# A change to a kernel

A Trainium2 kernel in Tile for eight cores. Each change is traced through the code before it is run; then its result is given, and at the end why.

## The inputs

From the reference program:

~~~python
D_MODEL = 1024
BATCH = 1
SEQ = 512
DEPTH = 2
GRID_W = 64
CTX_LEN = 256
N_MIXERS = 2
BLOCK = 128
WINDOW = 128
HEAD_DIM = 64
A_HEADS = D_MODEL // HEAD_DIM
A_KV_HEADS = max(1, A_HEADS // 8)
B_HEADS = D_MODEL // (2 * HEAD_DIM)
D_FF = 4 * D_MODEL
N_MOD = 6
ROPE_BASE = 10000.0
LN_EPS = 1e-5
SUBLN_EPS = 1e-5
NEG_INF = -1e30
DEEPNORM_ALPHA = (2 * DEPTH) ** 0.25
DEEPNORM_BETA = (8 * DEPTH) ** -0.25
N_A_LAYERS = (DEPTH + 1) // 2
N_B_LAYERS = DEPTH // 2
kernel_name = 'hybrid_swa_sink_diffattn_dit_block'
_drawn_inputs = setup_float32
def setup_float32(seed: int = 0) -> dict:
    key = jax.random.key(0)
    ks = jax.random.split(key, 32)
    D = D_MODEL
    f32 = jnp.float32
    def nrm(k, shape, fan_in, gain=1.0):
        return jax.random.normal(k, shape, f32) * (gain * fan_in ** -0.5)
    def small(k, shape, s):
        return jax.random.normal(k, shape, f32) * s
    return {
        'x': jax.random.normal(ks[0], (BATCH, SEQ, D), f32),
        'c': jax.random.normal(ks[1], (BATCH, D), f32),
        'ctx': jax.random.normal(ks[2], (BATCH, CTX_LEN, D), f32),
        'c_ctx': jax.random.normal(ks[3], (D,), f32),
        'w_ada': nrm(ks[4], (DEPTH, D, N_MOD * D), D, 0.5),
        'b_ada': small(ks[5], (DEPTH, N_MOD * D), 0.02),
        'ln1_g': 1.0 + small(ks[6], (DEPTH, D), 0.05),
        'ln1_b': small(ks[7], (DEPTH, D), 0.02),
        'ln2_g': 1.0 + small(ks[8], (DEPTH, D), 0.05),
        'ln2_b': small(ks[9], (DEPTH, D), 0.02),
        'a_wq': nrm(ks[10], (N_A_LAYERS, D, A_HEADS * HEAD_DIM), D),
        'a_wk': nrm(ks[11], (N_A_LAYERS, D, A_KV_HEADS * HEAD_DIM), D),
        'a_wv': nrm(ks[12], (N_A_LAYERS, D, A_KV_HEADS * HEAD_DIM), D),
        'a_wo': nrm(ks[13], (N_A_LAYERS, A_HEADS * HEAD_DIM, D), A_HEADS * HEAD_DIM, DEEPNORM_BETA),
        'a_sink': small(ks[14], (N_A_LAYERS, A_HEADS), 1.0),
        'b_wq': nrm(ks[15], (N_B_LAYERS, D, B_HEADS * 2 * HEAD_DIM), D),
        'b_wk': nrm(ks[16], (N_B_LAYERS, D, B_HEADS * 2 * HEAD_DIM), D),
        'b_wv': nrm(ks[17], (N_B_LAYERS, D, B_HEADS * 2 * HEAD_DIM), D),
        'b_wo': nrm(ks[18], (N_B_LAYERS, B_HEADS * 2 * HEAD_DIM, D), B_HEADS * 2 * HEAD_DIM, DEEPNORM_BETA),
        'b_lq1': small(ks[19], (N_B_LAYERS, HEAD_DIM), 0.1),
        'b_lk1': small(ks[20], (N_B_LAYERS, HEAD_DIM), 0.1),
        'b_lq2': small(ks[21], (N_B_LAYERS, HEAD_DIM), 0.1),
        'b_lk2': small(ks[22], (N_B_LAYERS, HEAD_DIM), 0.1),
        'b_subln_g': 1.0 + small(ks[23], (N_B_LAYERS, 2 * HEAD_DIM), 0.05),
        'mlp_w1': nrm(ks[24], (DEPTH, D, D_FF), D),
        'mlp_w2': nrm(ks[25], (DEPTH, D_FF, D), D_FF, DEEPNORM_BETA),
    }
def setup_float32(seed=0):
    import zlib
    import numpy as np
    out = dict(_drawn_inputs(seed))
    spreads = {}
    factors = {'ctx': 2.971,
     'b_ada': 3.228,
     'a_wq': 5.559,
     'a_wk': 5.555,
     'a_sink': 8.0,
     'b_lq1': 8.0,
     'b_lk1': 8.0,
     'b_lq2': 8.0,
     'b_lk2': 8.0,
     'b_subln_g': 8.0}
    for name, (base, spread) in spreads.items():
        noise = np.random.default_rng([zlib.crc32(name.encode()), seed]).standard_normal(out[name].shape)
        drawn = base * np.exp(spread * noise) if base else spread * noise
        out[name] = __import__('jax').numpy.asarray(drawn.astype(out[name].dtype))
    for name, factor in factors.items():
        out[name] = (out[name] * factor).astype(out[name].dtype)
    return out
def setup_inputs():
    return {k: jnp.asarray(v).astype(jnp.bfloat16) for k, v in setup_float32(0).items()}
~~~

## The kernel

This version passes the check below. Parts that the changes do not touch are left out, as marked.

~~~python
import math
import ml_dtypes
import numpy as np
import concourse.bass as bass
from concourse import mybir
from concourse.libnrt import (
    PhysicalAddress,
    get_dma_mask_from_physical,
    logical_to_physical_core_id,
)
BF = mybir.dt.bfloat16
F32 = mybir.dt.float32
ALU = mybir.AluOpType
ACT = mybir.ActivationFunctionType
AX = mybir.AxisListType
# ... lines 16 to 21 left out
KT = 8
TX = 64
TC = 32
T = TX + TC
# ... lines 26 to 33 left out
def _core_table():
# ... lines 35 to 41 left out
    for r in range(8):
        ws = 128 * (r // 4)
        win = slice(ws, ws + 384)
        own = slice(64 * r, 64 * r + 64)
# ... lines 46 to 75 left out
def kernel(tc, ins, outs):
    nc = tc.nc
    ins = {k: v[tuple(slice(None) for _ in v.shape)] for k, v in ins.items()}
    out = outs[0]
    core_tab = nc.inline_tensor(_core_table(), name="core_tab")
    shared_tab = nc.inline_tensor(_shared_table(), name="shared_tab")
    sink_tab = nc.inline_tensor(_sink_table(), name="sink_tab")
    with (
# ... lines 84 to 86 left out
        tc.psum_pool(name="pm", bufs=4) as pm,
        tc.psum_pool(name="pS", bufs=2) as pS,
    ):
        phase0 = tc.sbuf_pool(name="p0", bufs=1)
        p0 = phase0.__enter__()
        pid = nc.sync.partition_id()
        def mm_bank():
            return pm.tile([128, 512], F32, name="mm")
        def mm_bank_bf():
            return pm.tile([128, 1024], BF, name="mmb", tag="mm")
        c2 = p0.tile([128, 2], BF, name="c2")
# ... lines 98 to 134 stand in the diff
                ins_.ins,
                dep.ins.name,
                mybir.DependencyInfo(mybir.DependencyClass.Sync, mybir.DependencyReason.DATA),
                reason="load order",
            )
        def stream(dst, src, gate=None):
            d = nc.sync.dma_start(out=dst, in_=src)
            if len(issued) >= 4:
                after(d, issued[-4])
            if gate is not None:
                after(d, gate)
            issued.append(d)
        def load_w(src, gate=None):
            w = wp.tile([128, KT, 1024], BF, name="w", tag="w")
            v = src.rearrange("(k p) n -> p k n", p=128)
# ... lines 150 to 213 stand in the diff
            return vT[:, 16 * i + 8 * l : 16 * i + 8 * l + 8]
        xT = p0.tile([128, KT, 640], BF, name="xT")
        oT = p0.tile([128, KT, T], BF, name="oTown")
        def transpose_rows(src, dst, n, eng):
            ps = mm_bank_bf()
            v = ps[:, 0 : 8 * n].rearrange("p (k t) -> p k t", k=8)
            for k in range(8):
                nc.tensor.transpose(v[:, k, :], src[:, k * 128 : k * 128 + 128], ident[0:n, 0:n])
            if eng == 0:
                nc.vector.tensor_copy(dst, v)
            else:
                nc.scalar.copy(dst, v)
        for t in range(2):
            transpose_rows(xr_c[:, t, :], xT[:, :, t * 128 : t * 128 + 128], 128, t % 2)
# ... lines 228 to 240 stand in the diff
        for t in range(2):
            nc.vector.tensor_tensor(out=lp[:, t], in0=lqk[:, 2 * t], in1=lqk[:, 2 * t + 1], op=ALU.mult)
        nc.vector.tensor_reduce(out=ls[:], in_=lp[:], axis=AX.X, op=ALU.add)
        nc.scalar.activation(out=ls[:], in_=ls[:], func=ACT.Exp)
        nc.vector.tensor_tensor(out=nlam[:], in0=ls[:, 1:2], in1=ls[:, 0:1], op=ALU.subtract)
        nc.vector.tensor_scalar(out=nlam[:], in0=nlam[:], scalar1=-LAM_INIT, scalar2=None, op0=ALU.add)
        A0 = p0.tile([128, 8, 2], F32, name="A0")
        nc.vector.tensor_scalar(out=A0[:], in0=mod(0, 1), scalar1=1.0, scalar2=None, op0=ALU.add)
        sh0 = mod(0, 0)
        hT = xT
        hO = p0.tile([128, KT, T], BF, name="hO")
        def modulate(dst, src, k, j, eng=None):
            (eng or nc.vector).tensor_scalar(
                out=dst, in0=src, scalar1=A0[:, k, j : j + 1], scalar2=sh0[:, k, j : j + 1], op0=ALU.mult, op1=ALU.add
            )
# ... lines 256 to 263 stand in the diff
        kT = p0.tile([128, 640], BF, name="kT")
        ps_c, ps_w = mm_bank(), mm_bank()
        for k in range(KT):
            nc.tensor.matmul(ps_c[:, 0:256], wkv[:, 0, k, :], hT[:, k, 0:256], start=k == 0, stop=k == KT - 1)
            nc.tensor.matmul(ps_w[:, 0:384], wkv[:, 0, k, :], hT[:, k, 256:640], start=k == 0, stop=k == KT - 1)
        kraw = p0.tile([128, 384], BF, name="kraw")
        nc.vector.tensor_copy(kT[:, 0:256], ps_c[:, 0:256])
        nc.vector.tensor_copy(kraw[:], ps_w[:, 0:384])
        ps = mm_bank()
        nc.tensor.matmul(ps[:, 0:384], perm, kraw[:], start=True, stop=True)
        krs = p0.tile([128, 384], BF, name="krs")
        nc.vector.tensor_tensor(out=krs[:], in0=ps[:, 0:384], in1=sinw, op=ALU.mult)
        nc.vector.tensor_tensor(out=kraw[:], in0=kraw[:], in1=cosw, op=ALU.mult)
        nc.vector.tensor_tensor(out=kT[:, 256:640], in0=kraw[:], in1=krs[:], op=ALU.add)
        kX = p0.tile([128, 640], BF, name="kX")
        for lo, hi in ((0, 256), (256, 640)):
# ... lines 280 to 299 stand in the diff
            nc.tensor.matmul(v, perm, raw, start=True, stop=True)
            rs = wk.tile([128, 8, ncol], BF, name="rs")
            rc = wk.tile([128, 8, ncol], BF, name="rc")
            cb = coso.unsqueeze(1).to_broadcast([128, 8, ncol])
            sbb = sino.unsqueeze(1).to_broadcast([128, 8, ncol])
            nc.vector.tensor_tensor(out=rs[:], in0=v, in1=sbb, op=ALU.mult)
            nc.vector.tensor_tensor(out=rc[:], in0=raw, in1=cb, op=ALU.mult)
            nc.vector.tensor_tensor(out=dst, in0=rs[:], in1=rc[:], op=ALU.add)
        qraw = p0.tile([128, 8, TX], BF, name="qraw")
        qx = p0.tile([128, 8, TX], BF, name="qx")
        qc = p0.tile([128, 8, TC], BF, name="qc")
        for b in range(2):
            ps = mm_bank()
            v = ps[:, 0:384].rearrange("p (i t) -> p i t", i=4)
            for i in range(4):
                ii = 4 * b + i
# ... lines 316 to 386 stand in the diff
            nc.gpsimd.tensor_copy(t[:, :, 2:3], v2[:, :, 1:2])
            return t
        def bc(v3, n3):
            return v3[:, :, 0:n3].unsqueeze(3).to_broadcast([128, 8, n3, 32])
        def ln_affine(name, gl, bl, sc, sh, tn):
            A = sb.tile([128, 8, 2], F32, name=name + "A")
            B = sb.tile([128, 8, 2], F32, name=name + "B")
            nc.gpsimd.tensor_scalar(out=A[:], in0=sc, scalar1=1.0, scalar2=None, op0=ALU.add)
            nc.gpsimd.tensor_tensor(out=B[:], in0=A[:], in1=bl.unsqueeze(2).to_broadcast([128, 8, 2]), op=ALU.mult)
            nc.gpsimd.tensor_tensor(out=B[:], in0=B[:], in1=sh, op=ALU.add)
            nc.gpsimd.tensor_tensor(out=A[:], in0=A[:], in1=gl.unsqueeze(2).to_broadcast([128, 8, 2]), op=ALU.mult)
# ... lines 398 to 405 left out
        def res_affine(name, gl, bl):
            A = sb.tile([128, 8, 1], F32, name=name + "A")
            B = sb.tile([128, 8, 1], F32, name=name + "B")
            nc.gpsimd.tensor_scalar(out=A[:, :, 0], in0=gl, scalar1=ALPHA, scalar2=None, op0=ALU.mult)
            nc.gpsimd.tensor_scalar(out=B[:, :, 0], in0=bl, scalar1=ALPHA, scalar2=None, op0=ALU.mult)
            return A, B
        def add_residual(banks, gate3, xa, y, t):
            tmp = wk.tile([128, 8, t], F32, name="artmp")
            for b in range(2):
# ... lines 415 to 421 stand in the diff
                in0=banks[b][:, 0 : 4 * t].rearrange("p (m a u) -> p m a u", m=4, u=32),
                in1=bc(gate3, t // 32)[:, 4 * b : 4 * b + 4],
                op=ALU.mult,
            )
        def layer_norm_n(y, t):
            ps = mm_bank()
            for a in range(2):
                for k in range(KT):
                    nc.tensor.matmul(
                        ps[0:t, 2 * a : 2 + a], y[:, k, a, :], avg[:, 0 : 2 - a], start=k == 0, stop=k == KT - 1
                    )
            s = wk.tile([128, 4], F32, name="lns")
            rstd = wk.tile([128, 1], F32, name="lnr")
            nc.vector.tensor_copy(s[0:t, 0:2], ps[0:t, 0:2])
            nc.vector.tensor_scalar(out=s[0:t, 2:3], in0=ps[0:t, 2:3], scalar1=EPS, scalar2=None, op0=ALU.add)
# ... lines 437 to 443 stand in the diff
            )
            nc.vector.tensor_scalar(
                out=dg[0:t, 1],
                in0=ident[0:t, 0:t],
                scalar1=rstd[0:t, :],
                scalar2=s[0:t, 1:2],
                op0=ALU.mult,
                op1=ALU.mult,
            )
            pb = mm_bank()
# ... lines 454 to 474 left out
        def send(cc, dst, src, slot, sem):
            inc = 0
            for arm in tc.SwitchCoreId([POOL], n=128):
# ... lines 478 to 481 left out
                cc.remote_dma(dst, src, remote_sem=sem, pid=pa.pnc, routing_id=pa.rid, dma_engine_mask=mask_)
            return inc
        def proj(w_of, rhs, t):
            banks = [mm_bank(), mm_bank()]
            for b in range(2):
                for m in range(4):
                    mm = 4 * b + m
                    for k in range(KT):
                        nc.tensor.matmul(
                            banks[b][:, m * t : (m + 1) * t],
                            w_of[:, k, mm * 128 : mm * 128 + 128],
                            rhs[:, k, :],
                            start=k == 0,
# ... lines 495 to 501 stand in the diff
            own = None
            with tc.collective(replica_groups=GROUPS, shared_outs=[h2[:], rcv[:]], sems=7) as cc:
                pinc = cc.remote_sem_update_broadcast(cc.sems[6]).ins.remote_sem_inc()
                incs = [send(cc, h2[:, s], h2[:, 0], s, cc.sems[s - 1]) for s in (1, 2, 3)]
                for s in range(4):
                    if s:
                        cc.wait_inc(cc.sems[s - 1], incs[s - 1], acquire=[h2[:, s]])
                    for f4 in range(2):
                        ps = mm_bank()
# ... lines 511 to 517 stand in the diff
                                    start=k == 0,
                                    stop=k == KT - 1,
                                )
                        r = wk.tile([128, 4 * t], BF, name="relu", bufs=2)
                        nc.scalar.activation(out=r[:], in_=ps[:, 0 : 4 * t], func=ACT.Relu)
                        nc.vector.tensor_tensor(
                            out=u[:, s, f4 * 4 : f4 * 4 + 4, :].rearrange("p f t -> p (f t)"),
                            in0=r[:],
# ... lines 526 to 531 stand in the diff
                    if s:
                        for b in range(2):
                            gated(snd[:, s - 1, 4 * b : 4 * b + 4], banks, gate3, b, t)
                        rincs.append(send(cc, rcv[:, s - 1], snd[:, s - 1], s, cc.sems[2 + s]))
                    else:
                        own = banks
                for s in (1, 2, 3):
                    cc.wait_inc(cc.sems[2 + s], rincs[s - 1], acquire=[rcv[:, s - 1]])
                cc.wait_inc(cc.sems[6], pinc, acquire=[rcv[:]])
            for s in range(3):
                nc.vector.tensor_tensor(out=acc, in0=acc, in1=rcv[:, s], op=ALU.add)
            return own
# ... lines 544 to 548 left out
        g2 = tri(mod(0, 5), "g2_0")
        banks = proj(wo0, attT, T)
        y = sb.tile([128, 8, 2, T], BF, name="y0", tag="y", bufs=2)
        add_residual(banks, g1, xa[:], y, T)
        phase0.__exit__(None, None, None)
        phase1 = tc.sbuf_pool(name="p1", bufs=1, reuse_waits="tile")
        p1 = phase1.__enter__()
        n = layer_norm_n(y, T)
        h2 = p1.tile([128, 4, 8, T], BF, name="h2_0", tag="h2")
# ... lines 558 to 566 stand in the diff
        h1 = p1.tile([128, 8, T], BF, name="h1")
        affine(h1[:], n, A2, B2, T)
        xa2 = p1.tile([128, 8, TX], BF, name="xa2")
        nx = p1.tile([128, 8, TX], BF, name="nx")
        nc.gpsimd.tensor_copy(nx[:], n[:, :, 0:TX])
        affine1(xa2[:], nx, R2[0], R2[1], TX, nc.gpsimd)
        def alltoall(dst, src):
            with tc.collective(replica_groups=GROUPS, shared_outs=[dst], sems=1) as cc:
                inc = cc.remote_dma_broadcast_einops(dst, src, remote_sem=cc.sems[0], rearrange="R p S f -> S p R f")
                cc.wait_inc(cc.sems[0], inc, acquire=[dst])
# ... lines 577 to 579 left out
        banks = proj(wk1, h1, T)
# ... lines 581 to 588 left out
        for b in range(2):
            ps = mm_bank()
            for k in range(KT):
                nc.tensor.matmul(
                    ps[0:96, :], h1[:, k, :], wv1[:, k, 512 * b : 512 * b + 512], start=k == 0, stop=k == KT - 1
                )
            nc.scalar.copy(v1s[:, 4 * b : 4 * b + 4, :].rearrange("p s e -> p (s e)"), ps[0:96, :])
        alltoall(v1[:], v1s[:])
        q1raw = p1.tile([128, 8, TX], BF, name="q1raw")
        q1s = p1.tile([128, 8, TX], BF, name="q1s")
# ... lines 599 to 606 stand in the diff
        a1s = p1.tile([128, 8, TX], BF, name="a1s")
        a1 = p1.tile([128, 8, TX], BF, name="a1")
        q1f = q1[:].rearrange("p r t -> p (r t)")
# ... lines 610 to 631 stand in the diff
                    out=P[:].rearrange("p (a b) -> p a b", a=2),
# ... lines 633 to 649 stand in the diff
                ptv = pt[0:96, :].rearrange("p (r q) -> p r q", r=4)
                for r in range(4):
                    rr = 4 * hf + r
                    for t in range(2):
                        nc.tensor.matmul(
                            ptv[:, r, :], Ps[t][:, rr * 96 : rr * 96 + 96], dg[:, t], start=t == 0, stop=t == 1
                        )
                (nc.vector.tensor_copy if hf else nc.scalar.copy)(AT[:, 4 * hf : 4 * hf + 4, :], ptv)
# ... lines 658 to 671 stand in the diff
                out=a1s[:, 2 * b : 2 * b + 2, :].rearrange("p r t -> p (r t)"),
                in0=pt[:, 0:128],
                scalar1=sg[:],
# ... lines 675 to 680 stand in the diff
        R1 = res_affine("l1s", lnv(0, 1), lnv(1, 1))
        g2 = tri(mod(1, 5), "g2_1")
        banks = proj(wo1, a1, TX)
        y = sb.tile([128, 8, 2, TX], BF, name="y3", tag="y", bufs=2)
        add_residual(banks, g1, xa2[:], y, TX)
        n = layer_norm_n(y, TX)
        h2 = p1.tile([128, 4, 8, TX], BF, name="h2_1", tag="h2")
        affine(h2[:, 0], n, A1, B1, TX)
        xa3 = p1.tile([128, 8, TX], BF, name="xa3")
        affine1(xa3[:], n, R1[0], R1[1], TX, nc.gpsimd)
        own = mlp(1, h2, w1b, w2b, g2, xa3[:], TX)
# ... lines 692 to 700 left out
        pt = mm_bank_bf()
# ... lines 702 to 706 left out
        with tc.collective(replica_groups=GROUPS, shared_outs=[full[:]], sems=1) as cc:
            inc = cc.remote_dma_broadcast_einops(full[:], fr[:], remote_sem=cc.sems[0], repeat="R p f -> S p R f")
# ... lines 709 to 711 left out
~~~

## The check

Each version is built for the chip and then run in the instruction-level simulator with its race detector on. The run must end, and the outputs must be finite and agree with the reference within bounds. A version can fail by a data race, a semaphore race, a deadlock, NaN or inf, wrong values, a read of memory that it has not written, or a refusal by the build. The simulator fills memory that was never written with NaN and refuses most reads of bytes that still belong to an earlier tile. Tile gives a tile its slot at its first write; tiles of one tag take their slots in the order in which the code first writes them, while other ready work may be reordered; a deadlock over slots is found when the kernel is built.

## Change 1, to the kernel above

~~~diff
--- before.py
+++ after.py
@@ -98,37 +98,45 @@
         nc.scalar.dma_start(out=c2[:, 0:1], in_=ins["c"].rearrange("o p -> p o"), allow_slow_non_contiguous=True)
         nc.scalar.dma_start(out=c2[:, 1:2], in_=ins["c_ctx"].unsqueeze(1), allow_slow_non_contiguous=True)
         ada = [wp.tile([128, 6144], BF, name="ada0", tag="w")]
-        mhalf = sb.tile([128, T], F32, name="mhalf")
+        nc.sync.dma_start(out=ada[0][:, 0:2048], in_=ins["w_ada"][0, :, 0:2048])
+        vr = p0.tile([128, 2, 128], BF, name="vr")
+        tab = sb.tile([128, 640], BF, name="tab")
+        ident, avg, perm, swap, ones = (tab[:, 128 * i : 128 * i + 128] for i in range(5))
+        nc.scalar.dma_start(out=tab[:], in_=shared_tab[:, :])
+        nc.scalar.dma_start(out=vr[0:96, 0, :], in_=ins["b_ada"].rearrange("l (r p) -> (l r) p", p=128))
+        mhalf = sb.tile([128, 1], F32, name="mhalf")
         nc.vector.memset(mhalf[:], -0.5)
-        nc.sync.dma_start(out=ada[0][:, 0:2048], in_=ins["w_ada"][0, :, 0:2048])
-        tab = sb.tile([128, 640], BF, name="tab")
-        nc.scalar.dma_start(out=tab[:], in_=shared_tab[:, :])
-        ident, avg, perm, swap, ones = (tab[:, 128 * i : 128 * i + 128] for i in range(5))
+        cf = p0.tile([128, 2], F32, name="cf")
+        ce = p0.tile([128, 2], F32, name="ce")
+        scb = sb.tile([128, 2], BF, name="scb")
+        nc.vector.tensor_scalar(out=ce[:], in0=c2[:], scalar1=-80.0, scalar2=None, op0=ALU.max)
+        nc.scalar.activation(out=ce[:], in_=ce[:], func=ACT.Exp, scale=-1.0)
+        nc.vector.tensor_scalar(out=ce[:], in0=ce[:], scalar1=1.0, scalar2=None, op0=ALU.add)
+        nc.vector.reciprocal(out=cf[:], in_=ce[:])
+        nc.vector.tensor_tensor(out=scb[:], in0=cf[:], in1=c2[:], op=ALU.mult)
         xr = wp.tile([128, 6, 1024], BF, name="xr", tag="w")
         xr_c, xr_w, xr_o = xr[:, 0:2], xr[:, 2:5], xr[:, 5]
         nc.sync.dma_start(out=xr_c, in_=ins["ctx"][0].rearrange("(t p) d -> p t d", p=128))
         nc.sync.dma_start(
             out=xr_w, in_=ins["x"][0, bass.ds((pid // 4) * 128, 384), :].rearrange("(t p) d -> p t d", p=128)
         )
+        wkv = p0.tile([128, 2, KT, 128], BF, name="wkv")
+        nc.sync.dma_start(out=wkv[:, 0], in_=ins["a_wk"][0].rearrange("(k p) n -> p k n", p=128))
         nc.sync.dma_start(out=xr_o[0:64, :], in_=ins["x"][0, bass.ds(pid * 64, 64), :])
         nc.sync.dma_start(out=xr_o[64:96, :], in_=ins["ctx"][0, bass.ds(pid * 32, 32), :])
         ctab = sb.tile([128, 1280], BF, name="ctab")
         nc.sync.dma_start(out=ctab[:], in_=core_tab[bass.ds(pid * 128, 128), :])
-        vr = p0.tile([128, 2, 128], BF, name="vr")
-        nc.scalar.dma_start(out=vr[0:96, 0, :], in_=ins["b_ada"].rearrange("l (r p) -> (l r) p", p=128))
+        nc.sync.dma_start(out=wkv[:, 1], in_=ins["a_wv"][0].rearrange("(k p) n -> p k n", p=128))
         for i, n in enumerate(("ln1_g", "ln1_b", "ln2_g", "ln2_b")):
-            nc.scalar.dma_start(out=vr[16 * i : 16 * i + 16, 1, :], in_=ins[n].rearrange("l (r p) -> (l r) p", p=128))
-        nc.scalar.dma_start(out=vr[64:65, 1, :], in_=ins["b_subln_g"])
+            nc.gpsimd.dma_start(out=vr[16 * i : 16 * i + 16, 1, :], in_=ins[n].rearrange("l (r p) -> (l r) p", p=128))
+        nc.gpsimd.dma_start(out=vr[64:65, 1, :], in_=ins["b_subln_g"])
         stab = p0.tile([16, 268], BF, name="stab")
-        nc.scalar.dma_start(out=stab[:], in_=sink_tab[:, :])
+        nc.gpsimd.dma_start(out=stab[:], in_=sink_tab[:, :])
         sinkc = p0.tile([16, 1], BF, name="sinkc")
-        nc.scalar.dma_start(out=sinkc[:], in_=ins["a_sink"].rearrange("o h -> h o"), allow_slow_non_contiguous=True)
+        nc.gpsimd.dma_start(out=sinkc[:], in_=ins["a_sink"].rearrange("o h -> h o"), allow_slow_non_contiguous=True)
         lqk = p0.tile([128, 4, 64], BF, name="lqk")
         for i, n in enumerate(("b_lq1", "b_lk1", "b_lq2", "b_lk2")):
-            nc.scalar.dma_start(out=lqk[:, i, :], in_=ins[n][0].partition_broadcast(128))
-        wkv = p0.tile([128, 2, KT, 128], BF, name="wkv")
-        nc.sync.dma_start(out=wkv[:, 0], in_=ins["a_wk"][0].rearrange("(k p) n -> p k n", p=128))
-        nc.sync.dma_start(out=wkv[:, 1], in_=ins["a_wv"][0].rearrange("(k p) n -> p k n", p=128))
+            nc.gpsimd.dma_start(out=lqk[:, i, :], in_=ins[n][0].partition_broadcast(128))
         issued = []
         def after(ins_, dep):
             tc.add_manual_dep(
@@ -150,64 +158,59 @@
             for k in range(0, KT, 2):
                 stream(w[:, k : k + 2, :], v[:, k : k + 2, :], gate)
             return w
-        cf = p0.tile([128, 2], F32, name="cf")
-        ce = p0.tile([128, 2], F32, name="ce")
-        scb = sb.tile([128, 2], BF, name="scb")
-        nc.vector.tensor_scalar(out=ce[:], in0=c2[:], scalar1=-80.0, scalar2=None, op0=ALU.max)
-        nc.scalar.activation(out=ce[:], in_=ce[:], func=ACT.Exp, scale=-1.0)
-        nc.vector.tensor_scalar(out=ce[:], in0=ce[:], scalar1=1.0, scalar2=None, op0=ALU.add)
-        nc.vector.reciprocal(out=cf[:], in_=ce[:])
-        nc.vector.tensor_tensor(out=scb[:], in0=cf[:], in1=c2[:], op=ALU.mult)
         mods = sb.tile([128, 2, 48, 2], F32, name="mods")
         bT = sb.tile([128, 96], F32, name="bT")
         vT = sb.tile([128, 65], F32, name="vT")
-        def mod_chunks(l, lo, hi):
-            n = (hi - lo) * 2
+        def mod_chunks(parts):
+            n = 2 * sum(hi - lo for _, lo, hi in parts)
             ps = mm_bank()
-            for ch in range(lo, hi):
-                o = (ch - lo) * 2
-                nc.tensor.matmul(ps[:, o : o + 2], ada[l][:, ch * 128 : ch * 128 + 128], scb[:], start=True, stop=True)
-            mine = sb.tile([128, n], F32, name=f"mm{l}_{lo}")
-            ev = sb.tile([128, 8, n], F32, name=f"me{l}_{lo}")
+            o = 0
+            for l, lo, hi in parts:
+                for ch in range(lo, hi):
+                    nc.tensor.matmul(
+                        ps[:, o : o + 2], ada[l][:, ch * 128 : ch * 128 + 128], scb[:], start=True, stop=True
+                    )
+                    o += 2
+            mine = p0.tile([128, n], F32, name=f"mm{n}")
+            ev = p0.tile([128, 8, n], F32, name=f"me{n}")
             nc.vector.tensor_copy(mine[:], ps[:, 0:n])
             with tc.collective(replica_groups=GROUPS, shared_outs=[ev[:]], sems=1) as cc:
                 inc = cc.remote_dma_broadcast_einops(ev[:], mine[:], remote_sem=cc.sems[0], repeat="R p f -> S p R f")
                 cc.wait_inc(cc.sems[0], inc, acquire=[ev[:]])
                 trig = cc.last_trigger
-            dst = mods[:, l, lo:hi, :]
-            nc.vector.tensor_reduce(
-                out=dst.rearrange("p c j -> p (c j)"), in_=ev[:].rearrange("p r c -> p c r"), axis=AX.X, op=ALU.add
-            )
-            nc.vector.tensor_tensor(
-                out=dst,
-                in0=dst,
-                in1=bT[:, 48 * l + lo : 48 * l + hi].unsqueeze(2).to_broadcast([128, hi - lo, 2]),
-                op=ALU.add,
-            )
+            o = 0
+            for l, lo, hi in parts:
+                m = hi - lo
+                dst = mods[:, l, lo:hi, :]
+                nc.vector.tensor_reduce(
+                    out=dst.rearrange("p c j -> p (c j)"),
+                    in_=ev[:, :, o : o + 2 * m].rearrange("p r c -> p c r"),
+                    axis=AX.X,
+                    op=ALU.add,
+                )
+                nc.vector.tensor_tensor(
+                    out=dst,
+                    in0=dst,
+                    in1=bT[:, 48 * l + lo : 48 * l + hi].unsqueeze(2).to_broadcast([128, m, 2]),
+                    op=ALU.add,
+                )
+                o += 2 * m
             return trig
         def transpose_vecs():
             ps = mm_bank_bf()
             nc.tensor.transpose(ps[:, 0:96], vr[0:96, 0, :], ident[0:96, 0:96])
-            nc.tensor.transpose(ps[:, 128:193], vr[0:65, 1, :], ident[0:65, 0:65])
             nc.vector.tensor_copy(bT[:], ps[:, 0:96])
-            nc.vector.tensor_copy(vT[:], ps[:, 128:193])
+        gate0 = mod_chunks([(0, 0, 16)])
         transpose_vecs()
-        gate0 = mod_chunks(0, 0, 16)
         wq0 = load_w(ins["a_wq"][0], gate0)
-        wo0 = load_w(ins["a_wo"][0])
         for i in range(1, 3):
             stream(ada[0][:, 2048 * i : 2048 * i + 2048], ins["w_ada"][0, :, 2048 * i : 2048 * i + 2048])
-        w1 = load_w(ins["mlp_w1"][0])
         ada.append(wp.tile([128, 6144], BF, name="ada1", tag="w"))
         for i in range(3):
             stream(ada[1][:, 2048 * i : 2048 * i + 2048], ins["w_ada"][1, :, 2048 * i : 2048 * i + 2048])
+        wo0 = load_w(ins["a_wo"][0])
+        w1 = load_w(ins["mlp_w1"][0])
         w2 = load_w(ins["mlp_w2"][0])
-        wk1 = load_w(ins["b_wk"][0])
-        wv1 = load_w(ins["b_wv"][0])
-        wq1 = load_w(ins["b_wq"][0])
-        wo1 = load_w(ins["b_wo"][0])
-        w1b = load_w(ins["mlp_w1"][1])
-        w2b = load_w(ins["mlp_w2"][1])
         def mod(l, m):
             return mods[:, l, m * 8 : m * 8 + 8, :]
         def lnv(i, l):
@@ -228,13 +231,11 @@
         for t in range(3):
             transpose_rows(xr_w[:, t, :], xT[:, :, 256 + t * 128 : 384 + t * 128], 128, t % 2)
         transpose_rows(xr_o[0:96, :], oT[:], 96, 1)
-        sk = sb.tile([128, 12], F32, name="sk")
+        ps = mm_bank_bf()
+        nc.tensor.transpose(ps[:, 0:65], vr[0:65, 1, :], ident[0:65, 0:65])
+        nc.vector.tensor_copy(vT[:], ps[:, 0:65])
         sr = p0.tile([16, 12], BF, name="sr")
         nc.vector.tensor_tensor(out=sr[:], in0=stab[:, 256:268], in1=sinkc[:].to_broadcast([16, 12]), op=ALU.mult)
-        ps = mm_bank()
-        nc.tensor.matmul(ps[:, 0:8], stab[:, 0:128], sr[:, 0:8], start=True, stop=True)
-        nc.tensor.matmul(ps[:, 8:12], stab[:, 128:256], sr[:, 8:12], start=True, stop=True)
-        nc.vector.tensor_copy(sk[:], ps[:, 0:12])
         lp = p0.tile([128, 2, 64], F32, name="lp")
         ls = p0.tile([128, 2], F32, name="ls")
         nlam = sb.tile([128, 1], F32, name="nlam")
@@ -256,8 +257,14 @@
         for k in range(KT):
             modulate(hT[:, k, 0:256], xT[:, k, 0:256], k, 1)
             modulate(hT[:, k, 256:640], xT[:, k, 256:640], k, 0)
-            modulate(hO[:, k, 0:TX], oT[:, k, 0:TX], k, 0)
-            modulate(hO[:, k, TX:T], oT[:, k, TX:T], k, 1)
+        for j, sl in enumerate((slice(0, TX), slice(TX, T))):
+            shape = [128, KT, sl.stop - sl.start]
+            nc.gpsimd.tensor_tensor(
+                out=hO[:, :, sl], in0=oT[:, :, sl], in1=A0[:, :, j : j + 1].to_broadcast(shape), op=ALU.mult
+            )
+            nc.gpsimd.tensor_tensor(
+                out=hO[:, :, sl], in0=hO[:, :, sl], in1=sh0[:, :, j : j + 1].to_broadcast(shape), op=ALU.add
+            )
         cosw, coso = ctab[:, 0:384], ctab[:, 384:448]
         sinw, sino = ctab[:, 448:832], ctab[:, 832:896]
         mask = ctab[:, 896:1280]
@@ -280,20 +287,6 @@
             ps = mm_bank()
             nc.tensor.matmul(ps[:, 0 : hi - lo], swap, kT[:, lo:hi], start=True, stop=True)
             nc.scalar.copy(kX[:, lo:hi], ps[:, 0 : hi - lo])
-        vS = p0.tile([128, 5, 128], BF, name="vS")
-        for grp in ((0, 1, 2, 3), (4,)):
-            ps = mm_bank()
-            for i, t in enumerate(grp):
-                for k in range(KT):
-                    nc.tensor.matmul(
-                        ps[:, i * 128 : i * 128 + 128],
-                        hT[:, k, t * 128 : t * 128 + 128],
-                        wkv[:, 1, k, :],
-                        start=k == 0,
-                        stop=k == KT - 1,
-                    )
-            n = len(grp)
-            nc.scalar.copy(vS[:, grp[0] : grp[0] + n, :], ps[:, 0 : n * 128].rearrange("p (t n) -> p t n", t=n))
         def rope_own(raw, dst, ncol):
             ps = mm_bank()
             v = ps[:, 0 : 8 * ncol].rearrange("p (i t) -> p i t", i=8)
@@ -316,71 +309,109 @@
                 for k in range(KT):
                     lhs = wq0[:, k, ii * 128 : ii * 128 + 128]
                     nc.tensor.matmul(v[:, i, :], lhs, hO[:, k, :], start=k == 0, stop=k == KT - 1)
-            nc.vector.tensor_copy(qraw[:, 4 * b : 4 * b + 4, :], v[:, :, 0:TX])
-            nc.scalar.copy(qc[:, 4 * b : 4 * b + 4, :], v[:, :, TX:T])
+            nc.vector.tensor_scalar(
+                out=qraw[:, 4 * b : 4 * b + 4, :], in0=v[:, :, 0:TX], scalar1=0.125, scalar2=None, op0=ALU.mult
+            )
+            nc.scalar.mul(qc[:, 4 * b : 4 * b + 4, :], v[:, :, TX:T], 0.125)
         rope_own(qraw[:], qx[:], TX)
+        vS = p0.tile([128, 5, 128], BF, name="vS")
+        for grp in ((0, 1, 2, 3), (4,)):
+            ps = mm_bank()
+            for i, t in enumerate(grp):
+                for k in range(KT):
+                    nc.tensor.matmul(
+                        ps[:, i * 128 : i * 128 + 128],
+                        hT[:, k, t * 128 : t * 128 + 128],
+                        wkv[:, 1, k, :],
+                        start=k == 0,
+                        stop=k == KT - 1,
+                    )
+            n = len(grp)
+            nc.scalar.copy(vS[:, grp[0] : grp[0] + n, :], ps[:, 0 : n * 128].rearrange("p (t n) -> p t n", t=n))
+        mod_chunks([(0, 16, 48), (1, 0, 48)])
+        wk1 = load_w(ins["b_wk"][0])
         attT = p0.tile([128, 8, T], BF, name="attT")
-        def smax_unit(S_parts, sink_col, P, n):
+        zcol = p0.tile([16, 1], BF, name="zcol")
+        nc.gpsimd.memset(zcol[:], -1e30)
+        def keys(hh, g):
+            return (kT if hh == g else kX)[64 * hh : 64 * hh + 64]
+        def att_scores(un):
+            kind, i, hh = un
+            lo = 64 * hh
+            S = pS.tile([128, 2, 512], F32, name="S")
+            if kind:
+                lhs = qx[lo : lo + 64, 2 * i : 2 * i + 2, :].rearrange("p i t -> p (i t)")
+                kk, n, a, w = keys(hh, i // 2), 640, 2, 321
+                nc.tensor.matmul(S[:, 0, 0:320], lhs, kk[:, 0:320], start=True, stop=False)
+                nc.tensor.matmul(S[:, 1, 0:320], lhs, kk[:, 320:640], start=True, stop=False)
+                nc.tensor.matmul(S[:, 0, 256:320], ident, mask[:, 0:64], start=False, stop=True)
+                nc.tensor.matmul(S[:, 1, 0:320], ident, mask[:, 64:384], start=False, stop=True)
+                sel, col = stab[:, 0:128], 4 * hh + i
+                nc.tensor.matmul(S[:, 0, 320:321], sel, sr[:, col : col + 1], start=True, stop=True)
+                nc.tensor.matmul(S[:, 1, 320:321], sel, zcol[:], start=True, stop=True)
+            else:
+                lhs = qc[lo : lo + 64, 4 * i : 4 * i + 4, :].rearrange("p i t -> p (i t)")
+                n, a, w = 256, 1, 257
+                nc.tensor.matmul(S[:, 0, 0:256], lhs, keys(hh, i)[:, 0:256], start=True, stop=True)
+                sel, col = stab[:, 128:256], 8 + 2 * hh + i
+                nc.tensor.matmul(S[:, 0, 256:257], sel, sr[:, col : col + 1], start=True, stop=True)
+            P = wk.tile([128, 2, 322], BF, name="P", bufs=4)
             m = wk.tile([128, 4], F32, name="sm", bufs=6)
-            nc.vector.tensor_reduce(out=m[:, 0:1], in_=S_parts, axis=AX.XY, op=ALU.max)
-            nc.vector.tensor_scalar(
-                out=m[:, 1:2], in0=m[:, 0:1], scalar1=0.125, scalar2=sink_col, op0=ALU.mult, op1=ALU.max
-            )
-            nc.vector.tensor_scalar(out=m[:, 1:2], in0=m[:, 1:2], scalar1=-1.0, scalar2=None, op0=ALU.mult)
+            nc.vector.tensor_reduce(out=m[:, 0:1], in_=S[:, 0:a, 0:w], axis=AX.XY, op=ALU.max, negate=True)
             nc.scalar.activation(
-                out=P.rearrange("p (a b) -> p a b", a=S_parts.shape[1]),
-                in_=S_parts,
-                func=ACT.Exp,
-                bias=m[:, 1:2],
-                scale=0.125,
-                accum_out=m[:, 2:3],
-            )
-            nc.scalar.activation(out=m[:, 3:4], in_=sink_col, func=ACT.Exp, bias=m[:, 1:2])
-            nc.vector.tensor_tensor(out=m[:, 2:3], in0=m[:, 2:3], in1=m[:, 3:4], op=ALU.add)
-            nc.vector.reciprocal(out=m[:, 2:3], in_=m[:, 2:3])
-            nc.vector.tensor_scalar(out=P, in0=P, scalar1=m[:, 2:3], scalar2=None, op0=ALU.mult)
-        def pv_unit(P, n, hh, g, dst, a):
-            nt = n // 128
+                out=P[:, 0:a, 0:w], in_=S[:, 0:a, 0:w], func=ACT.Exp, bias=m[:, 0:1], accum_out=m[:, 2:3]
+            )
+            nc.vector.reciprocal(out=m[:, 3:4], in_=m[:, 2:3])
+            return P, m
+        def att_values(un, P, m, oS):
+            kind, i, hh = un
+            g = i // 2 if kind else i
+            nt = 5 if kind else 2
             pt = mm_bank_bf()
-            for j in range(nt):
-                nc.tensor.transpose(pt[:, j * 128 : j * 128 + 128], P[:, j * 128 : j * 128 + 128], ident)
+            if kind:
+                blocks = [(0, 0, 128), (0, 128, 256), (0, 256, 320), (1, 0, 128), (1, 128, 256), (1, 256, 320)]
+                blocks = [P[:, 0, 0:128], P[:, 0, 128:256], None, P[:, 1, 64:192], P[:, 1, 192:320]]
+            else:
+                blocks = [P[:, 0, 0:128], P[:, 0, 128:256]]
+            for j, src in enumerate(blocks):
+                sl = slice(j * 128, j * 128 + 128)
+                if src is None:
+                    nc.tensor.transpose(pt[0:64, sl], P[:, 0, 256:320], ident)
+                    nc.tensor.transpose(pt[64:128, sl], P[:, 1, 0:64], ident)
+                else:
+                    nc.tensor.transpose(pt[:, sl], src, ident)
             PT = wk.tile([128, 640], BF, name="PT", bufs=2)
-            nc.scalar.copy(PT[:, 0:n], pt[:, 0:n])
+            cutc = 256 if kind else 128
+            nc.vector.tensor_copy(PT[:, 0:cutc], pt[:, 0:cutc])
+            nc.scalar.copy(PT[:, cutc : nt * 128], pt[:, cutc : nt * 128])
             po = mm_bank()
-            lo = 64 * hh
             for j in range(nt):
                 nc.tensor.matmul(
-                    po[lo : lo + 64, 0:128],
+                    po[:, 0:64],
+                    PT[:, j * 128 : j * 128 + 128],
                     vS[:, j, 64 * g : 64 * g + 64],
-                    PT[:, j * 128 : j * 128 + 128],
                     start=j == 0,
                     stop=j == nt - 1,
                 )
-            nc.vector.tensor_copy(dst, po[lo : lo + 64, 0:128].rearrange("p (a t) -> p a t", a=a))
-        def keys(hh, g):
-            return (kT if hh == g else kX)[64 * hh : 64 * hh + 64]
-        for hh in range(2):
-            lo = 64 * hh
-            for g in range(2):
-                S = pS.tile([128, 2, 512], F32, name="S")
-                lhs = qc[lo : lo + 64, 4 * g : 4 * g + 4, :].rearrange("p i t -> p (i t)")
-                nc.tensor.matmul(S[:, 0, 0:256], lhs, keys(hh, g)[:, 0:256], start=True, stop=True)
-                P = wk.tile([128, 640], BF, name="P", bufs=4)
-                smax_unit(S[:, 0:1, 0:256], sk[:, 8 + 2 * hh + g : 9 + 2 * hh + g], P[:, 0:256], 256)
-                pv_unit(P[:, 0:256], 256, hh, g, attT[lo : lo + 64, 4 * g : 4 * g + 4, TX:T], 4)
-            for j in range(4):
-                g = j // 2
-                S = pS.tile([128, 2, 512], F32, name="S")
-                lhs = qx[lo : lo + 64, 2 * j : 2 * j + 2, :].rearrange("p i t -> p (i t)")
-                nc.tensor.matmul(S[:, 0, 0:320], lhs, keys(hh, g)[:, 0:320], start=True, stop=False)
-                nc.tensor.matmul(S[:, 1, 0:320], lhs, keys(hh, g)[:, 320:640], start=True, stop=False)
-                nc.tensor.matmul(S[:, 0, 256:320], ident, mask[:, 0:64], start=False, stop=True)
-                nc.tensor.matmul(S[:, 1, 0:320], ident, mask[:, 64:384], start=False, stop=True)
-                P = wk.tile([128, 640], BF, name="P", bufs=4)
-                smax_unit(S[:, :, 0:320], sk[:, 4 * hh + j : 4 * hh + j + 1], P[:], 640)
-                pv_unit(P[:], 640, hh, g, attT[lo : lo + 64, 2 * j : 2 * j + 2, 0:TX], 2)
-        mod_chunks(0, 16, 48)
-        mod_chunks(1, 0, 48)
+            nc.vector.tensor_scalar(
+                out=oS[:, 64 * hh : 64 * hh + 64], in0=po[:, 0:64], scalar1=m[:, 3:4], scalar2=None, op0=ALU.mult
+            )
+            if hh:
+                pt = mm_bank_bf()
+                nc.tensor.transpose(pt[:, 0:128], oS[:], ident)
+                a = 2 if kind else 4
+                dst = attT[:, 2 * i : 2 * i + 2, 0:TX] if kind else attT[:, 4 * i : 4 * i + 4, TX:T]
+                nc.scalar.copy(dst, pt[:, 0:128].rearrange("p (a t) -> p a t", a=a))
+        units = [(k, i, hh) for k, i in ((1, 0), (1, 1), (1, 2), (1, 3), (0, 0), (0, 1)) for hh in range(2)]
+        pend = {}
+        oS = None
+        for n in range(len(units) + 2):
+            if n >= 2:
+                if units[n - 2][2] == 0:
+                    oS = wk.tile([128, 128], BF, name="oS", bufs=2)
+                att_values(units[n - 2], *pend.pop(n - 2), oS)
+            if n < len(units):
+                pend[n] = att_scores(units[n])
         def tri(v2, name):
             t = sb.tile([128, 8, 3], F32, name=name)
             nc.gpsimd.tensor_copy(t[:, :, 0:2], v2[:, :, 0:1].to_broadcast([128, 8, 2]))
@@ -415,7 +446,8 @@
                 sl = slice(4 * b, 4 * b + 4)
                 gated(tmp[:, sl, :], banks, gate3, b, t)
                 nc.vector.tensor_tensor(out=y[:, sl, 0, :], in0=tmp[:, sl, :], in1=xa[:, sl, :], op=ALU.add)
-                nc.scalar.activation(out=y[:, sl, 1, :], in_=y[:, sl, 0, :], func=ACT.Square)
+                last = nc.scalar.activation(out=y[:, sl, 1, :], in_=y[:, sl, 0, :], func=ACT.Square)
+            return last
         def gated(dst, banks, gate3, b, t):
             nc.vector.tensor_tensor(
                 out=dst.rearrange("p m (a u) -> p m a u", u=32),
@@ -437,7 +469,7 @@
             nc.vector.scalar_tensor_tensor(
                 out=s[0:t, 3:4], in0=s[0:t, 0:1], scalar=s[0:t, 1:2], in1=s[0:t, 2:3], op0=ALU.mult, op1=ALU.add
             )
-            nc.gpsimd.tensor_tensor(out=rstd[0:t, :], in0=s[0:t, 3:4], in1=mhalf[0:t, 0:1], op=ALU.pow)
+            nc.gpsimd.tensor_tensor(out=rstd[0:t, :], in0=s[0:t, 3:4], in1=mhalf[0:t, :], op=ALU.pow)
             dg = wk.tile([128, 2, t], BF, name="lnd")
             nc.vector.tensor_scalar(
                 out=dg[0:t, 0], in0=ident[0:t, 0:t], scalar1=rstd[0:t, :], scalar2=None, op0=ALU.mult
@@ -495,7 +527,7 @@
                             stop=k == KT - 1,
                         )
             return banks
-        def mlp(l, h2, w1s, w2s, gate3, acc, t):
+        def mlp(l, h2, w1s, w2s, gate3, acc, t, hook=None):
             u = p1.tile([128, 4, 8, t], BF, name=f"u{l}", tag="u")
             snd = p1.tile([128, 3, 8, t], BF, name=f"snd{l}", tag="snd")
             rcv = p1.tile([128, 3, 8, t], BF, name=f"rcv{l}", tag="rcv")
@@ -511,7 +543,7 @@
                         for f in range(4):
                             ff = f4 * 4 + f
                             for k in range(KT):
-                                nc.tensor.matmul(
+                                last = nc.tensor.matmul(
                                     ps[:, f * t : (f + 1) * t],
                                     w1s[:, k, ff * 128 : ff * 128 + 128],
                                     h2[:, s, k, :],
@@ -526,6 +558,8 @@
                             in1=r[:],
                             op=ALU.mult,
                         )
+                    if s == 1 and hook is not None:
+                        hook(last)
                 rincs = []
                 for s in (1, 2, 3, 0):
                     banks = proj(w2s, u[:, s], t)
@@ -558,9 +592,15 @@
         affine(h2[:, 0], n, A1, B1, T)
         xa1 = p1.tile([128, 8, T], BF, name="xa1")
         affine1(xa1[:], n, R1[0], R1[1], T, nc.gpsimd)
-        own = mlp(0, h2, w1, w2, g2, xa1[:], T)
+        late = {}
+        def load_kvq(gate):
+            late["wv1"] = load_w(ins["b_wv"][0], gate)
+            late["wq1"] = load_w(ins["b_wq"][0])
+        own = mlp(0, h2, w1, w2, g2, xa1[:], T, load_kvq)
+        wv1, wq1 = late["wv1"], late["wq1"]
         y2 = sb.tile([128, 8, 2, T], BF, name="y2", tag="y", bufs=2)
-        add_residual(own, g2, xa1[:], y2, T)
+        gate = add_residual(own, g2, xa1[:], y2, T)
+        wo1 = load_w(ins["b_wo"][0], gate)
         n = layer_norm_n(y2, T)
         A2, B2 = ln_affine("l1i", lnv(2, 0), lnv(3, 0), mod(1, 1), mod(1, 0), T)
         R2 = res_affine("l1r", lnv(2, 0), lnv(3, 0))
@@ -599,8 +639,12 @@
         q1 = p1.tile([128, 8, TX], BF, name="q1")
         banks = proj(wq1, h1[:, :, 0:TX], TX)
         for b in range(2):
-            nc.vector.tensor_copy(
-                q1raw[:, 4 * b : 4 * b + 4, :].rearrange("p i t -> p (i t)"), banks[b][:, 0 : 4 * TX]
+            nc.vector.tensor_scalar(
+                out=q1raw[:, 4 * b : 4 * b + 4, :].rearrange("p i t -> p (i t)"),
+                in0=banks[b][:, 0 : 4 * TX],
+                scalar1=0.125,
+                scalar2=None,
+                op0=ALU.mult,
             )
         rope_own(q1raw[:], q1s[:], TX)
         alltoall(q1[:], q1s[:])
@@ -610,22 +654,21 @@
         k1f = k1[:].rearrange("p r t -> p (r t)")
         sg = p1.tile([128, 1], F32, name="sg")
         nc.gpsimd.tensor_scalar(out=sg[:], in0=vT[:, 64:65], scalar1=1.0 - LAM_INIT, scalar2=None, op0=ALU.mult)
-        for b in range(4):
-            Ps, sm = [], wk.tile([128, 8], F32, name="sm1", bufs=3)
+        def diff_scores(b):
+            Ps, sm = [], wk.tile([128, 8], F32, name="sm1", bufs=4)
             for t in range(2):
                 lo = 64 * t
                 S = pS.tile([128, 2, 512], F32, name="S")
                 for hh in range(2):
-                    nc.tensor.matmul(
+                    first = nc.tensor.matmul(
                         S[:, hh, 0:384],
                         q1f[lo : lo + 64, b * 128 : b * 128 + 128],
                         k1f[lo : lo + 64, hh * 384 : hh * 384 + 384],
                         start=True,
                         stop=True,
                     )
-                nc.vector.tensor_reduce(out=sm[:, t : t + 1], in_=S[:, :, 0:384], axis=AX.XY, op=ALU.max)
-                nc.vector.tensor_scalar(
-                    out=sm[:, t : t + 1], in0=sm[:, t : t + 1], scalar1=-0.125, scalar2=None, op0=ALU.mult
+                nc.vector.tensor_reduce(
+                    out=sm[:, t : t + 1], in_=S[:, :, 0:384], axis=AX.XY, op=ALU.max, negate=True
                 )
                 P = wk.tile([128, 768], BF, name="P1", tag="P", bufs=4)
                 nc.scalar.activation(
@@ -633,17 +676,19 @@
                     in_=S[:, :, 0:384],
                     func=ACT.Exp,
                     bias=sm[:, t : t + 1],
-                    scale=0.125,
                     accum_out=sm[:, 2 + t : 3 + t],
                 )
                 Ps.append(P)
+            if b == 0:
+                late["first"] = first
+            return Ps, sm
+        def diff_values(b, Ps, sm):
             nc.vector.reciprocal(out=sm[:, 4:6], in_=sm[:, 2:4])
-            nc.vector.tensor_tensor(out=sm[:, 5:6], in0=sm[:, 5:6], in1=nlam[:], op=ALU.mult)
             dg = wk.tile([128, 2, 128], BF, name="dg", bufs=2)
-            for t in range(2):
-                nc.vector.tensor_scalar(
-                    out=dg[:, t], in0=ident, scalar1=sm[:, 4 + t : 5 + t], scalar2=None, op0=ALU.mult
-                )
+            nc.vector.tensor_scalar(out=dg[:, 0], in0=ident, scalar1=sm[:, 4:5], scalar2=None, op0=ALU.mult)
+            nc.vector.tensor_scalar(
+                out=dg[:, 1], in0=ident, scalar1=sm[:, 5:6], scalar2=nlam[:], op0=ALU.mult, op1=ALU.mult
+            )
             AT = wk.tile([96, 8, 128], BF, name="AT", tag="PT", bufs=2)
             for hf in range(2):
                 pt = mm_bank()
@@ -658,14 +703,18 @@
             po = mm_bank()
             for r in range(8):
                 nc.tensor.matmul(po[:, 0:128], AT[:, r, :], v1[:, r, :], start=r == 0, stop=r == 7)
-            o2 = wk.tile([128, 128], BF, name="o2")
+            o2 = wk.tile([128, 128], BF, name="o2", bufs=2)
+            o1 = wk.tile([128, 128], F32, name="o1", bufs=2)
             nc.scalar.activation(out=o2[:], in_=po[:, 0:128], func=ACT.Square, accum_out=sm[:, 6:7])
+            nc.scalar.copy(o1[:], po[:, 0:128])
+            return o1, sm
+        def diff_norm(b, o1, sm):
             nc.vector.tensor_scalar(
                 out=sm[:, 6:7], in0=sm[:, 6:7], scalar1=1.0 / 128, scalar2=EPS, op0=ALU.mult, op1=ALU.add
             )
-            nc.gpsimd.tensor_tensor(out=sm[:, 6:7], in0=sm[:, 6:7], in1=mhalf[:, 0:1], op=ALU.pow)
-            on = wk.tile([128, 128], BF, name="on")
-            nc.vector.tensor_scalar(out=on[:], in0=po[:, 0:128], scalar1=sm[:, 6:7], scalar2=None, op0=ALU.mult)
+            nc.gpsimd.tensor_tensor(out=sm[:, 7:8], in0=sm[:, 6:7], in1=mhalf[:], op=ALU.pow)
+            on = wk.tile([128, 128], BF, name="on", bufs=2)
+            nc.vector.tensor_scalar(out=on[:], in0=o1[:], scalar1=sm[:, 7:8], scalar2=None, op0=ALU.mult)
             pt = mm_bank_bf()
             nc.tensor.transpose(pt[:, 0:128], on[:], ident)
             nc.vector.tensor_scalar(
@@ -675,6 +724,16 @@
                 scalar2=None,
                 op0=ALU.mult,
             )
+        sc_, va_ = {}, {}
+        for b in range(6):
+            if b < 4:
+                sc_[b] = diff_scores(b)
+            if 1 <= b < 5:
+                va_[b - 1] = diff_values(b - 1, *sc_[b - 1])
+            if b >= 2:
+                diff_norm(b - 2, *va_[b - 2])
+        w1b = load_w(ins["mlp_w1"][1], late["first"])
+        w2b = load_w(ins["mlp_w2"][1])
         alltoall(a1[:], a1s[:])
         g1 = tri(mod(1, 2), "g1_1")
         A1, B1 = ln_affine("l1m", lnv(0, 1), lnv(1, 1), mod(1, 4), mod(1, 3), TX)
~~~

### Trace

1. The diff, hunk by hunk.
 - Head loads: `vr`, `tab`, `ada0` and `wkv` loads reordered; small loads moved to the gpsimd queue; `mhalf` shrinks to [128,1]; the silu chain (`cf`, `ce`, `scb`) moves up.
 - `mod_chunks(parts)`: one PSUM bank and one collective for several (l, lo, hi) ranges; `mine` and `ev` move from `sb` to `p0`, named by n. `transpose_vecs` drops `vT`. The first `mod_chunks` call now stands before `transpose_vecs()`. The order of tag "w" tiles changes.
 - `vT` gets its own transpose after `xT`; `sk` and its two matmuls go.
 - `hO` modulate moves to gpsimd with broadcasts.
 - `vS` moves after the q projection; q is scaled by 0.125 at evacuation.
 - Layer 0 attention: sink as an extra score column, `P` [128,2,322], swapped PV product, `oS`, a two-unit pipeline; the late `mod_chunks` and `wk1` load move in front of it.
 - `add_residual` returns an instruction; the pow operand becomes `mhalf[0:t, :]`; `mlp` gains `hook`; `wv1`, `wq1`, `wo1`, `w1b`, `w2b` load late.
 - Layer 1 attention: three stages, `negate=True`, `sm` column 7, `o1`, bufs changes.

2. Head loads. `c2` is written by two DMAs above the silu chain, so `ce` has its source. `scb` is written before `mod_chunks` reads it. `-80.0` with max keeps exp(80) finite in fp32. `ident` is a view of `tab`, loaded before any transpose. `vr[0:96, 0, :]` and `vr[0:65, 1, :]` are covered: 4 × 16 = 64 rows plus row 64. Both DMA queues write disjoint parts. This closes.

3. `mod_chunks([(0, 0, 16)])` by hand. n = 2 × 16 = 32. The matmuls for ch = 0..15 write `ps[:, 0:2]` to `ps[:, 30:32]`, each start and stop, reading `ada[0]` columns 0..2047, which the first sync DMA wrote. `mine` [128,32] is copied from `ps`; `ev` [128,8,32] arrives through the collective with `acquire=[ev[:]]`. The reduce writes `mods[:, 0, 0:16, :]`, 32 values, from `ev[:, :, 0:32]`. The shapes agree.

4. The same call then issues `nc.vector.tensor_tensor(out=dst, in0=dst, in1=bT[:, 48 * l + lo : 48 * l + hi]...)`, which is `bT[:, 0:16]`. Who has written `bT`? The tile is made by `bT = sb.tile([128, 96], F32, name="bT")`, which writes nothing. Its only printed writer is `nc.vector.tensor_copy(bT[:], ps[:, 0:96])` inside `transpose_vecs`. Defining that function runs nothing. The call order in the new text is `gate0 = mod_chunks([(0, 0, 16)])`, then `transpose_vecs()`. The old text had `transpose_vecs()` first.

5. Could the scheduler put the copy first anyway? Dependencies come from the order in which accesses are traced. The read of `bT` is traced before the write, so the pair is a write-after-read: the copy must wait for the add, never the reverse. Both are also Vector instructions. No legal reordering supplies the bias. A tile gets its slot at its first write, and at this read `bT` has had none. The read therefore touches a tile without contents: either it is refused as a read of unwritten memory, or, if let through, it yields the NaN fill. The first event is the unwritten read.

6. Does some left-out line write `bT` earlier? The tile is created in this hunk, and all lines between creation and the call are printed: `vT`, the two `def` bodies, the call. None writes it. The finding stands on every core and schedule.

7. The second call, `[(0, 16, 48), (1, 0, 48)]`: n = 2 × 80 = 160 columns of a 512-column bank. o runs 0..63 for layer 0 and 64..159 for layer 1; the reduce slices are `ev[:, :, 0:64]` and `ev[:, :, 64:160]`. `bT[:, 16:48]` and `bT[:, 48:96]` are written by then. `ada` has been appended before the call, and both ada tiles are streamed. Names `mm32` and `mm160` differ. This closes.

8. `vT` now: the transpose writes `ps[:, 0:65]` and the copy fills all 65 columns before `lnv` or `vT[:, 64:65]` is used. `sr` reads `stab` and `sinkc`, both loaded. Closes.

9. `hO` on gpsimd: `oT`, `A0` and `sh0` all lie in SBUF, so the rule that GpSimd cannot reach PSUM is kept. The in-place add reads the same partitions its own core wrote, so the Trainium skill's warning about another core's partitions is not met. But `sh0` is the unbiased or NaN-bearing `mods`, so step 4's fault would spread here.

10. Layer 0 scores. In bank 0, the group at 0:320 starts, the mask adds onto 256:320, and only then `S[:, 0, 320:321]` starts with `start=True`. Per the Trainium skill's PSUM page that clears bits over the bank but not data, and nothing accumulates on 0:320 later. Bank 1 behaves the same with `zcol`, which holds -1e30 from a memset. Width 321 lies within 322 of `P`. Closes.

11. Values. The sequence is 256 context plus 384 window columns: bank 0 holds keys 0..319, bank 1 holds 320..639. Blocks are 0:128, 128:256, then 256:320 with 0:64 of bank 1, then 64:192, 192:320: five blocks of 128. Sink columns are never transposed but are in `accum_out`. `PT` is filled to 640 by the two copies. The output scale uses `m[:, 3:4]`, written by the reciprocal. For n = 2 `oS` is made at hh = 0, for n = 3 its other half is written and it is transposed; for n = 13 unit 11 closes the last pair. At most three `P` tiles are live against bufs=4. Closes.

12. Late loads. `hook(last)` fires once at s = 1; `late` has both tiles before `wv1, wq1` are read. `late["first"]` is set at b = 0, before `w1b` uses it. The slot count of `wp` is on a left-out line, so a slot cycle cannot be counted; nothing printed shows one.

13. Layer 1 pipeline: b = 0..5 runs scores 0..3, values 0..3, norms 0..3. `sm` has three live sets against bufs=4, `P` four live against 4. `o1` in SBUF frees `po` early. The pow writes column 7, the read takes column 7. Closes.

14. Weighing: the single certain fault is the read of `bT[:, 0:16]` ahead of its only writer, met in the first adaLN step, before any output. NaN would be a consequence of that read, not an earlier event. The forecast is a failure by a read of memory never written.

Verdict before the run: it reads memory that it has not written, or goes out of bounds (chance of passing: 3 in 100).

### Result

The version read memory that it had not written, or went out of bounds.

~~~text
concourse.bass_interp.WorkerFailure: Worker process crashed during simulation: 1 (exit code 1), 2 (exit code 1), 3 (exit code 1), 4 (exit code 1), 5 (exit code 1), 6 (exit code 1), 7 (exit code 1)
Worker 1 raised RuntimeError: Attempt to read data for sbuf tensor bT_158 (id: 21) accessed memory that's uninitialized
(The other workers' errors are in this exception's `raised`, and on stderr.)
~~~

## Trying a fix

Steps 4 and 5 found this. `bT_158` in the message is the tile `bT`, refused on worker 1 because `bT[:, 0:16]` is read before its only writer. The repair must trace `transpose_vecs()` before the first bias add; exchanging the two calls does so.

~~~diff
--- before.py
+++ after.py
@@ -201,6 +201,6 @@
             nc.tensor.transpose(ps[:, 0:96], vr[0:96, 0, :], ident[0:96, 0:96])
             nc.vector.tensor_copy(bT[:], ps[:, 0:96])
+        transpose_vecs()
         gate0 = mod_chunks([(0, 0, 16)])
-        transpose_vecs()
         wq0 = load_w(ins["a_wq"][0], gate0)
         for i in range(1, 3):
~~~

The copy into `bT` now comes first, so the bias add becomes an ordinary read after a write. Its sources, `vr[0:96, 0, :]` and `ident`, are loaded above. Two `mm` banks are written in the other order, with four available, so no slot cycle arises. The first fault stopped the run early: the late weight loads, the rebuilt attention or the collectives' buffers in `p0` may still hide another, though their printed shapes and tile counts agree. Chance of passing: 83 in 100.

The patched version passed the check.

The run confirms that the exchange cures the fault; the patched version was not run on a chip. The order it adds, copy before bias add, is the one needed. It gives up one part of the change: the first `mod_chunks` matmuls are no longer traced ahead of the `vr` transpose. No other printed place shows the same slip. The remaining hunks passed together, and no run tested any of them alone.

## Why change 1 failed

The rule that decides the case is the check's: a Vector instruction's read of an SBUF tile that was never written fails. A dependency follows the order in which accesses are traced, so a writer traced later cannot supply an earlier read. Before the change, the call `transpose_vecs()` stood above the first `mod_chunks` and protected the same add.

A chip would be harmed too (not run). The code would add whatever bytes lay in SBUF to chunks 0 to 15 of layer 0, which are `mod(0, 0)` and `mod(0, 1)`, the source of `sh0` and `A0`.

The trace in hindsight. Step 4 decided it, by setting the call order against the writer of `bT`; step 5 rightly ruled out rescue by the scheduler.

Step 5 left open refusal or NaN fill; the message shows refusal. Step 12 rested on a left-out line, the slot count of `wp`; the patched version keeps that load order, so the check, whose build finds slot deadlocks, found no slot cycle there. It also keeps the score, value and late-load code of steps 10 to 13, which passed with it.

To carry over. When a change reorders calls to local helper functions, list the outer tiles that each body reads and writes, and check that the bytes of each read have been written by code traced before it.
